# A change to a kernel

A Trainium2 kernel in Tile. Each change is traced through the code before it is run; then its result is given, and at the end why.

## The inputs

From the reference program:

~~~python
D_MODEL = 2048
BATCH = 1
SEQ = 256
DEPTH = 2
N_MEM = 256
N_A_LAYERS = DEPTH // 2
N_B_LAYERS = DEPTH - N_A_LAYERS
GLA_HEADS = 4
GLA_DK = D_MODEL // 8
GLA_DV = 3 * D_MODEL // 16
GLA_QK_WIDTH = GLA_HEADS * GLA_DK
GLA_V_WIDTH = GLA_HEADS * GLA_DV
GLA_GATE_RANK = 16
GLA_GATE_TAU = 16.0
GLA_CHUNK = 64
FOX_HEADS = 12
FOX_HEAD_DIM = D_MODEL // 16
FOX_WIDTH = FOX_HEADS * FOX_HEAD_DIM
FOX_BLOCK = 128
MEM_HEADS = 4
MEM_HEAD_DIM = D_MODEL // 16
MEM_WIDTH = MEM_HEADS * MEM_HEAD_DIM
A_MIX_WIDTH = GLA_V_WIDTH + MEM_WIDTH
B_MIX_WIDTH = FOX_WIDTH + MEM_WIDTH
A_IN_WIDTH = 2 * GLA_QK_WIDTH + GLA_V_WIDTH + GLA_GATE_RANK + GLA_V_WIDTH + MEM_WIDTH
B_IN_WIDTH = FOX_WIDTH + MEM_WIDTH
FFN_HIDDEN = 11 * D_MODEL // 4
CONV_WIDTH = 3
EPS = 1e-6
kernel_name = 'hybrid_gla_fox_yoco_block'
_drawn_inputs = setup_inputs
def setup_inputs(seed: int = 0) -> dict:
    key = jax.random.key(seed)
    ks = jax.random.split(key, 24)
    def nrm(k, shape, scale):
        return jax.random.normal(k, shape, jnp.float32) * scale
    out_scale = (2.0 * DEPTH) ** -0.5
    return {
        'x': nrm(ks[0], (BATCH, SEQ, D_MODEL), 1.0),
        'mem': nrm(ks[1], (BATCH, N_MEM, D_MODEL), 1.0),
        'norm_mix': 1.0 + nrm(ks[2], (DEPTH, D_MODEL), 0.02),
        'norm_ffn': 1.0 + nrm(ks[3], (DEPTH, D_MODEL), 0.02),
        'norm_mem': 1.0 + nrm(ks[4], (D_MODEL,), 0.02),
        'norm_final': 1.0 + nrm(ks[5], (D_MODEL,), 0.02),
        'mem_w_kv': nrm(ks[6], (DEPTH, D_MODEL, 2 * MEM_WIDTH), D_MODEL ** -0.5),
        'gla_w_in': nrm(ks[7], (N_A_LAYERS, D_MODEL, A_IN_WIDTH), D_MODEL ** -0.5),
        'gla_w_gate_up': nrm(ks[8], (N_A_LAYERS, GLA_GATE_RANK, GLA_QK_WIDTH), GLA_GATE_RANK ** -0.5),
        'gla_b_gate': 1.0 + nrm(ks[9], (N_A_LAYERS, GLA_QK_WIDTH), 0.5),
        'gla_norm': 1.0 + nrm(ks[10], (N_A_LAYERS, GLA_V_WIDTH), 0.02),
        'gla_w_out': nrm(ks[11], (N_A_LAYERS, A_MIX_WIDTH, D_MODEL), A_MIX_WIDTH ** -0.5 * out_scale),
        'fox_kv_norm': 1.0 + nrm(ks[12], (D_MODEL,), 0.02),
        'fox_w_kv': nrm(ks[13], (D_MODEL, 2 * FOX_WIDTH + FOX_HEADS), D_MODEL ** -0.5),
        'fox_b_f': 3.0 + nrm(ks[14], (FOX_HEADS,), 1.0),
        'fox_w_in': nrm(ks[15], (N_B_LAYERS, D_MODEL, B_IN_WIDTH), D_MODEL ** -0.5),
        'fox_w_out': nrm(ks[16], (N_B_LAYERS, B_MIX_WIDTH, D_MODEL), B_MIX_WIDTH ** -0.5 * out_scale),
        'ffn_w_up': nrm(ks[17], (DEPTH, D_MODEL, 2 * FFN_HIDDEN), D_MODEL ** -0.5),
        'ffn_conv_w': nrm(ks[18], (DEPTH, CONV_WIDTH, 2 * FFN_HIDDEN), CONV_WIDTH ** -0.5),
        'ffn_conv_b': nrm(ks[19], (DEPTH, 2 * FFN_HIDDEN), 0.01),
        'ffn_w_down': nrm(ks[20], (DEPTH, FFN_HIDDEN, D_MODEL), FFN_HIDDEN ** -0.5 * out_scale),
    }
def setup_inputs(seed=0):
    import zlib
    import numpy as np
    out = dict(_drawn_inputs(seed))
    spreads = {}
    factors = {'norm_mix': 4.762,
     'norm_ffn': 4.94,
     'norm_mem': 8.0,
     'norm_final': 2.743,
     'gla_norm': 8.0,
     'fox_kv_norm': 8.0,
     'ffn_conv_b': 8.0}
    for name, (base, spread) in spreads.items():
        noise = np.random.default_rng([zlib.crc32(name.encode()), seed]).standard_normal(out[name].shape)
        drawn = base * np.exp(spread * noise) if base else spread * noise
        out[name] = __import__('jax').numpy.asarray(drawn.astype(out[name].dtype))
    for name, factor in factors.items():
        out[name] = (out[name] * factor).astype(out[name].dtype)
    return out
~~~

## The kernel

This version passes the check below. Parts that the changes do not touch are left out, as marked.

~~~python
import math
from contextlib import ExitStack
import numpy as np
import concourse.bacc as bacc
import concourse.bass as bass
import concourse.tile as tile
from concourse import mybir
from concourse._compat import with_exitstack
from concourse.bass_utils import run_bass_kernel_spmd
F32 = mybir.dt.float32
F32R = mybir.dt.float32r
I32 = mybir.dt.int32
AF = mybir.ActivationFunctionType
ALU = mybir.AluOpType
PSUM = bass.MemoryType.PSUM
P = 128
T = 256
D = 2048
KC = D // P
HID = 5632
EPS = 1e-6
GLA_H, DK, DV = 4, 256, 384
FOX_H, HD = 12, 128
MEM_H = 4
RANK = 16
TAU = 16.0
BIG = 1e30
PARTS = ((0, 16), (16, 32), (32, 44))
LEVELS = (64, 16, 4)
VERSIONS = ((0, 48), (48, 32), (80, 16))
NVER = 96
NUNIT = 1024
AHEAD = 300
OG_EARLY = 2
WARM = 9
FV_PARTS = ((0, 376), (376, 764), (764, 1152), (1152, 1536))
G_Q, G_K, G_V = 0, 1024, 2048
G_R = G_V + GLA_H * DV
G_OG = G_R + RANK
G_MQ = G_OG + GLA_H * DV
F_K, F_V, F_L = 0, 1536, 3072
def _panels():
    full = list(range(KC))
    out = []
    def fm(key, w, c0, kcs=full, second=None):
        cols = [(c0, 256)] if second is None else [(c0, 128), (second, 128)]
        out.append((key, w, kcs, cols, 4))
    def tm(key, w, c0, n, kcs=full, more=()):
        out.append((key, w, kcs, [(c0, n), *more], 2))
    tm(("mv", 0), ("mem_w_kv", 0), 512, 512)
# ... lines 51 to 67 left out
    def ffn(l):
        for p, (lo, hi) in enumerate(PARTS):
            for j in range(lo, hi):
                fm(("up", l, j), ("ffn_w_up", l), j * P, second=HID + j * P)
            for f in range(4):
                tm(("down", l, p, f), ("ffn_w_down", l), f * 512, 512, list(range(lo, hi)))
# ... lines 74 to 89 left out
def _layout():
    where, off = {}, 0
    for key, _, kcs, cols, per in _panels():
        n = sum(c[1] for c in cols)
        units = []
        for u in range(0, len(kcs), per):
            units.append((off, kcs[u : u + per], n))
            off += P * per * n
        where[key] = units
    return where, off
_GAINS = ("mix0", "mix1", "ffn0", "ffn1", "mem", "kv")
C_GAIN = {g: i * KC for i, g in enumerate(_GAINS)}
G_N = len(_GAINS) * KC
C_GN = 0
C_BG = C_GN + 12
C_BF = C_BG + 8
C_N = C_BF + 1
M_ID, M_ONE, M_FOX, M_SCAN, M_LVL = 0, 128, 256, 512, 768
M_EYE = M_LVL + NVER * len(LEVELS)
M_N = M_EYE + 64
@with_exitstack
def _trunk(ctx: ExitStack, tc: tile.TileContext, xt, xtok, memt, wp, wgu, gns, gfin, cnv, par, msk, out):
    nc = tc.nc
    where, _ = _layout()
    V, S, TE = nc.vector, nc.scalar, nc.tensor
    const = ctx.enter_context(tc.tile_pool(name="const", bufs=1))
    wpool = ctx.enter_context(tc.tile_pool(name="wpool", bufs=4))
    sm = ctx.enter_context(tc.tile_pool(name="small", bufs=2))
    pacc = ctx.enter_context(tc.tile_pool(name="pacc", bufs=4, space=PSUM))
    pwork = ctx.enter_context(tc.tile_pool(name="pwork", bufs=1, space=PSUM))
    gains = const.tile([P, G_N], F32, name="gains")
    part = const.tile([P, C_N], F32, name="part")
    mask = const.tile([P, M_N], F32, name="mask")
    ident = mask[:, M_ID : M_ID + P]
# ... lines 124 to 126 left out
    def gain(name, i):
        c = C_GAIN[name] + i
        return gains[:, c : c + 1]
    onesr = const.tile([P, P], F32R, name="onesr")
    nc.gpsimd.memset(onesr.bitcast(F32), 1.0)
    eps = const.tile([P, 1], F32, name="eps")
    nc.gpsimd.memset(eps, EPS)
    x = [const.tile([P, 2, 512], F32, name=f"x{f}") for f in range(4)]
    bufA = [const.tile([P, 2, T], F32R, name=f"A{i}", tag=f"A{i}") for i in range(KC)]
    bufB = [const.tile([P, 2, T], F32R, name=f"B{i}", tag=f"B{i}") for i in range(KC)]
    mk = [const.tile([P, MEM_H, T], F32, name=f"mk{l}", tag=f"mk{l}") for l in range(2)]
    mv = [const.tile([P, 2, MEM_H * HD], F32, name=f"mv{l}", tag=f"mv{l}") for l in range(2)]
    with tc.high_priority(offset=2 * AHEAD):
        V.memset(bufB[KC - 1].bitcast(F32), 0.0)
        warm = pwork.tile([P, 512], F32, name="ps_o", tag="o", bufs=1)
        for i in range(WARM):
            TE.matmul(warm, bufB[KC - 1][:, 0, :P], bufB[KC - 1], start=i == 0, stop=i == WARM - 1)
    loads, casts, ends = [], [], []
    def work(tag, bufs=1):
        return pwork.tile([P, 512], F32, name="ps_" + tag, tag=tag, bufs=bufs)
    def split_unit(unit, pool=wpool, pieces=1, before=None):
        off, kcs, n = unit
        w = len(kcs) * n
        with tc.high_priority(offset=AHEAD):
            raw = wpool.tile([P, NUNIT], F32, name="raw", tag="raw", bufs=4)
            hi = pool.tile([P, NUNIT], F32R, name="whi", tag="whi", bufs=4 if pool is wpool else 3)
            lo = pool.tile([P, NUNIT], F32R, name="wlo", tag="wlo", bufs=4 if pool is wpool else 3)
            src = wp[off : off + P * w].rearrange("(p n) -> p n", p=P)
            for i in range(pieces):
                s = slice(i * w // pieces, (i + 1) * w // pieces)
                loads.append(nc.sync.dma_start(raw[:, s], src[:, s]))
            for i in range(pieces):
                s = slice(i * w // pieces, (i + 1) * w // pieces)
                if before is not None:
                    before(i)
                casts.append(S.activation(hi[:, s], raw[:, s], AF.Copy))
                V.tensor_tensor(lo[:, s], raw[:, s], hi[:, s].bitcast(F32), ALU.subtract)
        return hi, lo
    def proj_fm(key, src, evac, between=None):
        panels_fm([key], src, [evac], [(0, 0, 0), (0, 1, 0), (0, 0, 1), (0, 1, 1), (0, 2, 1), (0, 3, 1), (0, 2, 0),
                                       (0, 3, 0)], between)
    def three_fm(keys, src, evacs):
        head = [(u, low) for u, low in ((0, 0), (1, 0), (0, 1), (1, 1), (2, 1), (2, 0))]
        panels_fm(keys, src, evacs, [(p, *t) for p in range(3) for t in head]
                  + [(0, 3, 1), (0, 3, 0), (1, 3, 0), (1, 3, 1), (2, 3, 1), (2, 3, 0)])
    def panels_fm(keys, src, evacs, turns, between=None):
        units = [where[key] for key in keys]
        acc = [[work("s", 2) if p == 1 else pacc.tile([P, 512], F32, name="acc", tag="acc") for _ in range(2)]
               for p in range(len(keys))]
        base = min(min(u[1]) for u in units[0])
        ready = {}
        for at, (p, u, low) in enumerate(turns):
# ... lines 179 to 184 left out
            for j, kc in enumerate(units[p][u][1]):
                both = src[kc - base]
                for c in range(2):
# ... lines 188 to 190 left out
                    else:
                        mm = TE.matmul(acc[p][c], w[:, s], both, start=u == j == 0, stop=end and j == 3)
            if end:
                ends.append(mm)
                with tc.high_priority(offset=2 * AHEAD if len(keys) > 1 and p == 0 else 0):
                    for c in range(2):
                        evacs[p](c, acc[p][c])
    def whole(a):
        t = sm.tile([P, T], F32, name="part1", tag="part1")
        S.activation(t, a[:, T:], AF.Copy)
        r = sm.tile([P, T], F32, name="wholes", tag="wholes")
        V.tensor_tensor(r, a[:, :T], t, ALU.add)
        return r
    def proj_tm(key, src, evac, spare=None, first=None):
        units = where[key]
        n = units[0][2]
        base = min(min(u[1]) for u in units)
        acc = [pacc.tile([P, 512], F32, name="acc", tag="acc") for _ in range(2)]
        ahead = 0 if spare is None else 4
        ready = {}
        end = len(units) - 1
        for i in range(len(units) + ahead):
            turns = [(b, u) for b, u in ((0, i), (1, i - ahead)) if 0 <= u <= end]
            if i <= end:
                if first is not None:
                    ready[i] = first(i, units[i])
                else:
                    ready[i] = split_unit(units[i], pool=wpool if spare is None or i < 3 else spare)
            passes = [(b, u, low) for low in range(2) for b, u in turns]
            if any(u == end for _, u in turns):
                passes.sort(key=lambda t: t[0])
            steps = [(*t, j) for t in passes for j in range(len(units[t[1]][1]))]
            if first is not None and i == 0:
                steps.sort(key=lambda t: t[3])
            for b, u, low, j in steps:
                kcs = units[u][1]
                w = ready[u][low][:, j * n : (j + 1) * n]
                for part in range(2 - low):
                    mm = TE.matmul(acc[b][:, :n], src[kcs[j] - base][:, part, b * P : (b + 1) * P], w,
                                   start=u == 0 and low == part == j == 0,
                                   stop=u == end and low == 1 and j == len(kcs) - 1)
                if u == end and low and j == len(kcs) - 1:
                    ends.append(mm)
                    evac(b, acc[b][:, :n])
    def turned(pool, bank, width, col, parts=False):
        t = pool.tile([P, T], F32, name="narrow", tag="tmp", bufs=5)
        nc.gpsimd.memset(t, 0.0)
        def take(b, a):
            o = [t[:, b * P + i : b * P + i + width] for i in (0, 32, 64)]
            if not parts:
                S.activation(o[0], a, AF.Copy, scale=col[:, b : b + 1])
                return
            for i in range(2):
                S.activation(o[i].bitcast(F32R), a, AF.Copy, scale=col[:, b : b + 1])
            V.scalar_tensor_tensor(o[2], a, col[:, b : b + 1], o[0], ALU.mult, ALU.subtract)
        def turn():
            for b in range(2):
                bs = slice(b * P, (b + 1) * P)
                TE.transpose(bank[:, bs], t[:, bs], ident)
            return bank[:, :T]
        return take, turn
    def split(dst, i, src, g=None):
        hi, lo = dst[i][:, 0, :], dst[i][:, 1, :]
        if g is None:
            S.activation(hi, src, AF.Copy)
            V.tensor_tensor(lo, src, hi.bitcast(F32), ALU.subtract)
        else:
            S.activation(hi, src, AF.Copy, scale=g)
            V.scalar_tensor_tensor(lo, src, g, hi.bitcast(F32), ALU.mult, ALU.subtract)
    def split_turned(dst, i, z, name):
        g = gain(name, i)
        hi, lo = (dst[i][:, part, :].rearrange("p (b q j) -> p b q j", b=2, q=4) for part in range(2))
        src = z[:, :, i % 4].rearrange("p q b j -> p b q j")
        S.activation(hi, src, AF.Copy, scale=g)
        for b in range(2):
            V.scalar_tensor_tensor(lo[:, b], src[:, b], g, hi[:, b].bitcast(F32), ALU.mult, ALU.subtract)
    class Norm:
        def __init__(self, n, tag="x"):
            self.n, self.tag = n, tag
            self.acc = self.y = self.r = None
        def add(self, src):
            sq = sm.tile([P, T], F32, name="sq", tag="sq", bufs=2)
            S.activation(sq, src, AF.Square)
            if self.acc is None:
                self.acc = sq
            else:
                acc = sm.tile([P, T], F32, name="ssq", tag="ssq", bufs=2)
                V.tensor_tensor(acc, self.acc, sq, ALU.add)
                self.acc = acc
        def mean(self):
            ps = work("t")
            for b in range(2):
                bs = slice(b * P, (b + 1) * P)
                TE.matmul(ps[:, bs], self.acc[:, bs], ones, start=True, stop=True)
            v = sm.tile([P, 2], F32, name="nv", tag="nv")
            V.tensor_scalar(v, ps[:, 0 : P + 1 : P], 1.0 / self.n, EPS, ALU.mult, ALU.add)
            return v
        def newton(self, y, v, times):
            t = sm.tile(list(y.shape), F32, name="nt", tag="nt" + str(y.shape[1]))
            for _ in range(times):
                V.tensor_tensor(t, y, y, ALU.mult)
                V.tensor_tensor(t, t, v, ALU.mult)
                V.tensor_scalar(t, t, -0.5, 1.5, ALU.mult, ALU.add)
                V.tensor_tensor(y, y, t, ALU.mult)
        def col(self):
            if self.y is None:
                v = self.mean()
                if self.tag == "o":
                    self.y = sm.tile([P, 2], F32, name="ny", tag="nyo")
# ... lines 300 to 303 left out
                i1 = sm.tile([P, 2], I32, name="ni", tag="ni")
                V.tensor_scalar(i1, v.bitcast(I32), 1, None, ALU.arith_shift_right)
                self.y = sm.tile([P, 2], F32, name="ny", tag="ny" + self.tag)
# ... lines 307 to 309 left out
        def row(self):
            if self.r is None:
                y = self.col()
                y2 = [sm.tile([P, 2, 1], F32R, name=f"y{i}", tag=f"y{i}") for i in range(2)]
                V.tensor_copy(y2[0], y.unsqueeze(2))
                V.tensor_tensor(y2[1], y.unsqueeze(2), y2[0].bitcast(F32), ALU.subtract)
                pr = work("t")
                for i, yi in enumerate(y2):
                    dg = sm.tile([P, 2, P], F32R, name="dg", tag="sq", bufs=2)
                    V.tensor_tensor(dg, ident.unsqueeze(1).to_broadcast([P, 2, P]),
                                    yi.bitcast(F32).to_broadcast([P, 2, P]), ALU.mult)
                    self.spread = TE.matmul(pr[:, :T], onesr, dg, start=i == 0, stop=i == 1)
                self.r = sm.tile([P, T], F32, name="row", tag="rowx" if self.tag == "x" else "row",
                                 bufs=2 if self.tag == "x" else 1)
                self.made = S.activation(self.r, pr[:, :T], AF.Copy)
            return self.r
    class StreamNorm(Norm):
        def __init__(self):
            super().__init__(D)
            self.sums = sm.tile([P, 2, 8], F32, name="sums", tag="sums")
        def add(self, f, b):
            for i in range(2):
                sq = sm.tile([P, T], F32, name="sq", tag="sq", bufs=2)
                S.activation(sq, x[f][:, b, i * T : (i + 1) * T], AF.Square,
                             accum_out=self.sums[:, b, 2 * f + i : 2 * f + i + 1])
        def mean(self):
            s = sm.tile([P, 2], F32, name="nm", tag="nm")
            V.tensor_reduce(s, self.sums, axis=mybir.AxisListType.X, op=ALU.add)
            v = sm.tile([P, 2], F32, name="nv", tag="nv")
            V.tensor_scalar(v, s, 1.0 / D, EPS, ALU.mult, ALU.add)
            return v
    def place(buf, i, name, dtype=F32R):
        return const.tile([P, 2, T], dtype, name=f"{name}{i}", tag=f"{buf}{i}")
    def move(dst, src, on_act=lambda q, c: False):
        for q in range(4):
            for c in range(4):
                (nc.scalar if on_act(q, c) else nc.sync).dma_start(
                    dst[32 * c : 32 * (c + 1), q], src[32 * q : 32 * (q + 1), c])
    def some(q, c):
        return c == 1 or c == 3 and q < 2
    def halves(dst, src):
        S.activation(dst[0], src, AF.Copy)
        V.tensor_tensor(dst[1], src, dst[0].bitcast(F32), ALU.subtract)
    def mem_parts(l, buf):
        kv = [[place(buf, 2 * i + h, f"kv{l}") for h in range(2)] for i in range(4)]
        for i in range(2):
            halves(kv[i], mk[l][:, 2 * i : 2 * i + 2, :])
            halves(kv[2 + i], mv[l][:, i, :].rearrange("p (a t) -> p a t", t=T))
        return kv
    def in_parts(out, lhs, rhs, first=True, last=True):
        for i, (a, b) in enumerate(((0, 0), (0, 1), (1, 0))):
            TE.matmul(out, lhs[a], rhs[b], start=first and i == 0, stop=last and i == 2)
    def mem_softmax(pool, kv, q, hd, b):
        ps = work("s", 2)
        in_parts(ps[:, :T], [t[:, b * P : (b + 1) * P] for t in q], [t[:, hd % 2, :] for t in kv[hd // 2]])
        mn = sm.tile([P, 1], F32, name="mn", tag="mn", bufs=4)
        V.tensor_reduce(mn, ps[:, :T], axis=mybir.AxisListType.X, op=ALU.min)
        p = pool.tile([P, T], F32, name="p", tag="tmp", bufs=5)
        rs = sm.tile([P, 1], F32, name="rs", tag="rs", bufs=4)
        S.activation(p, ps[:, :T], AF.Exp, bias=mn, scale=-1.0, accum_out=rs)
        shares(p, rs)
        return p
    def shares(p, rsum):
        rc = sm.tile([P, 1], F32, name="rc", tag="rc", bufs=4)
        V.reciprocal(rc, rsum)
        V.tensor_scalar(p, p, rc, None, ALU.mult)
    def turn_blocks(p, pt):
        for j, c in enumerate(pt):
            TE.transpose(c, p[:, j * P : (j + 1) * P], ident)
    def mem_product(kv, hd, pts):
        po = work("o")
        for j in range(2):
            vj = [t.rearrange("p a t -> p (a t)")[:, hd * HD : (hd + 1) * HD] for t in kv[2 + j]]
            in_parts(po[:, :T], vj, [t[:, j * T : (j + 1) * T] for t in pts], j == 0, j == 1)
        return po[:, :T]
    def mem_attention(pool, kv, q, hd, dst):
        q2 = [pool.tile([P, T], F32R, name="mqp", tag="tmp", bufs=5) for _ in range(2)]
        halves(q2, q)
        pt = work("t")
        for b in range(2):
            turn_blocks(mem_softmax(pool, kv, q2, hd, b), [pt[:, j * T + b * P : j * T + (b + 1) * P] for j in range(2)])
        pts = [pool.tile([P, 512], F32R, name="pts", tag="ed", bufs=2) for _ in range(2)]
        halves(pts, pt)
        split(dst, 12 + hd, mem_product(kv, hd, pts))
    def mem_scores(pool, kv, q, hd, y):
        q2 = [pool.tile([P, T], F32R, name="mqp", tag="tmp", bufs=5) for _ in range(2)]
        halves(q2, q)
        for b in range(2):
            p = mem_softmax(pool, kv, q2, hd, b)
            V.transpose(y[:, :, hd % 2, :, b, :], p.rearrange("p (k c i) -> p c k i", c=4, i=32))
    def by_blocks(t):
        return t.rearrange("p (q h k b j) -> p q h k b j", q=4, h=2, k=2, b=2)
    def split_blocks(dst, i, ps):
        hi, lo = (dst[i][:, part, :].rearrange("p (b q j) -> p b q j", b=2, q=4) for part in range(2))
        src = ps.rearrange("p (q b j) -> p b q j", q=4, b=2)
        S.activation(hi, src, AF.Copy)
        V.tensor_tensor(lo, src, hi.bitcast(F32), ALU.subtract)
    def mem_values(pool, kv, pair, z, dst):
        for hd in range(2 * pair, 2 * pair + 2):
            pts = [pool.tile([P, 512], F32R, name="pts", tag="ed", bufs=2) for _ in range(2)]
            halves([t.rearrange("p (k q n) -> p k q n", k=2, q=4) for t in pts],
                   z[:, :, hd % 2].rearrange("p q k b j -> p k q (b j)"))
            split_blocks(dst, 12 + hd, mem_product(kv, hd, pts))
    nrm = Norm(D, "m")
    nx = StreamNorm()
    with tc.tile_pool(name="load", bufs=1) as lp:
        mraw = [lp.tile([P, KC + 4 * T], F32, name=f"mt{i}") for i in range(4)]
        mt = [t[:, KC:].rearrange("p (c t) -> p c t", t=T) for t in mraw]
        def first_unit(u, unit):
            g, half = divmod(u, 2)
            at = KC + 2 * half * T
            with tc.high_priority(offset=AHEAD):
                if u == 0:
                    for s in (slice(0, at + T), slice(at + T, at + 2 * T)):
                        nc.scalar.dma_start(mraw[0][:, s], memt[0, :, s])
                    S.preload_act_table_set("natural_log_exp_and_others")
                else:
                    nc.sync.dma_start(mraw[g][:, at : at + 2 * T], memt[g, :, at : at + 2 * T])
            def chunk(i):
                for c in ((i,) if u == 0 else range(2)):
                    split(bufA, 2 * u + c, mt[g][:, 2 * half + c, :], mraw[0][:, 2 * u + c : 2 * u + c + 1])
            ready = split_unit(unit, pieces=2 if u == 0 else 1, before=chunk)
            if u == 3:
                nc.sync.dma_start(gains, gns)
                nc.sync.dma_start(mask[:, :M_FOX], msk[:, :M_FOX])
            return ready
        def mk_out(l, j):
            def evac(c, a):
                V.tensor_tensor(mk[l][:, 2 * j + c, :], whole(a), nrm.row(), ALU.mult)
            return evac
        def mv_out(l):
            return lambda b, a: S.activation(mv[l][:, b, :], a, AF.Copy, scale=nrm.col()[:, b : b + 1])
        def squares():
            sq, acc = [lp.tile([P, 4, T], F32, name=n) for n in ("sq4", "ssq4")]
            with tc.issue_after(casts[-1].ins):
                for g in range(4):
                    S.activation(sq if g else acc, mt[g], AF.Square)
                    if g:
                        V.tensor_tensor(acc, acc, sq, ALU.add)
            V.tensor_tensor(acc[:, :2, :], acc[:, :2, :], acc[:, 2:, :], ALU.add)
            V.tensor_tensor(acc[:, 0, :], acc[:, 0, :], acc[:, 1, :], ALU.add)
            nrm.acc = acc[:, 0, :]
            with tc.high_priority(offset=AHEAD):
                nrm.row()
# ... lines 454 to 457 left out
        xf = [lp.tile([P, T], F32, name=f"xf{i}") for i in range(KC)]
# ... lines 459 to 477 left out
    def gla(nx):
        h, mix = bufB, bufA
        with tc.tile_pool(name="gla", bufs=1) as gp:
# ... lines 481 to 485 left out
            glr = gp.tile([P, T], F32R, name="glr")
            def values(hd):
                return gp.tile([P, 2, DV], F32, name="gv", tag="gv", bufs=2)
            v0 = values(0)
            take, turn = turned(gp, work("t"), RANK, nx.col(), True)
            def first_values(b, a):
                S.activation(v0[:, b, :], a[:, :DV], AF.Copy, scale=nx.col()[:, b : b + 1])
                take(b, a[:, DV:])
                if b:
                    S.activation(glr, turn(), AF.Copy)
            proj_tm(("gv", 0), h, first_values)
            kv = mem_parts(0, "A")
            ys = [const.tile([P, MEM_H * T], F32, name=f"y{i}", tag=tag) for i, tag in enumerate(("mk0", "mv0"))]
            later = gp.tile([P, 9, T], F32, name="later")
            zs = [by_blocks(later[:, 4 * i : 4 * i + 4].rearrange("p a t -> p (a t)")) for i in range(2)]
            def take_mq(j):
                def evac(c, a):
                    q = gp.tile([P, T], F32, name="mq", tag="tmp", bufs=5)
                    V.scalar_tensor_tensor(q, whole(a), -(HD ** -0.5), nx.row(), ALU.mult, ALU.mult)
                    mem_scores(gp, kv, q, 2 * j + c, by_blocks(ys[j]))
                    if c:
                        move(zs[j], by_blocks(ys[j]), some)
                proj_fm(("mq", 0, j), h, evac)
            for j in range(2):
                take_mq(j)
            lent = const.tile([P, MEM_H, T], F32, name="att", tag="mk0").rearrange("p f t -> p (f t)")
# ... lines 512 to 514 left out
            gdd0 = const.tile([P, 2, MEM_H * HD], F32, name="gdd0", tag="mv0").rearrange("p b n -> p (b n)")
            gdd0 = gdd0[:, : 8 * NVER].rearrange("p (a n) -> p a n", n=NVER)
            def gates(hd):
                bc = gp.tile([P, 2, T], F32, name="bc", tag="bc", bufs=2)
                raw = gp.tile([P, DK], F32, name="wgraw", tag="wgraw")
                nc.sync.dma_start(raw, wgu[hd])
                wg = gp.tile([P, DK], F32R, name="wg", tag="wg")
                S.activation(wg, raw, AF.Copy)
                V.tensor_tensor(wg[32:64], raw[32:64], wg[32:64].bitcast(F32), ALU.subtract)
                for c in range(2):
# ... lines 525 to 528 left out
                    e = gp.tile([P, T], F32, name="ge", tag="tmp", bufs=5)
# ... lines 530 to 532 left out
                    mz = gp.tile([P, T], F32, name="gm", tag="tmp", bufs=5)
# ... lines 534 to 537 left out
            def core(hd, q, k, bc, ahead):
                at = att[hd % 2]
                e1 = gp.tile([P, 2, T], F32, name="ge1", tag="ed", bufs=2)
                d1 = gp.tile([P, 2, T], F32, name="gd1", tag="ed", bufs=2)
                q1, k1 = gq1, gk1
                et = sm.tile([P, 2, 2], F32, name="get", tag="get")
# ... lines 544 to 557 left out
                for li, B in enumerate(LEVELS):
                    H = B // 4
                    dd = gp.tile([P, 8, NVER], F32, name="gdd", tag="gdd", bufs=2) if li else gdd0
# ... lines 561 to 566 left out
                    if H > 1:
                        kt = ks[li % 2]
                        de = gp.tile([P, 2, T], F32, name="gde", tag="ed", bufs=2)
# ... lines 570 to 616 left out
                for li, B in enumerate(LEVELS):
                    H = B // 4
# ... lines 619 to 643 left out
            def scale(hd, nrm, os, _):
                for j, o in enumerate(os):
                    f = C_GN + 3 * hd + j
                    V.scalar_tensor_tensor(o, o, part[:, f : f + 1], nrm.row(), ALU.mult, ALU.mult)
            def take_og(j):
                def evac(c, a):
                    i = 2 * j + c
                    mix[i] = place("A", i, "mix")
                    g = gp.tile([P, T], F32, name="gate", tag="tmp", bufs=5)
                    V.tensor_tensor(g, whole(a), nx.row(), ALU.mult)
                    S.activation(g, g, AF.Silu)
                    V.tensor_tensor(g, g, on[i], ALU.mult)
                    split(mix, i, g)
                proj_fm(("og", j), h, evac)
            for hd in range(GLA_H):
                bc = gates(hd)
                q = gp.tile([P, 2, T], F32, name="gq", tag="gq", bufs=2)
                k = gp.tile([P, 2, T], F32, name="gk", tag="gk", bufs=2)
# ... lines 662 to 688 left out
    def fox(nx, vt, stash):
        hk, hq, mix = bufB, bufA, bufB
        with (
            tc.tile_pool(name="fox", bufs=1) as fp,
            tc.tile_pool(name="foxd", bufs=1, space=bass.MemoryType.DRAM) as dp,
        ):
            cdram = dp.tile([FOX_H, T], F32, name="cdram")
            kt = fp.tile([P, FOX_H, T], F32, name="fkt")
            def fk_out(j):
                return lambda c, a: V.tensor_tensor(kt[:, 2 * j + c, :], whole(a), nx.row(), ALU.mult)
            three_fm([("fk", j) for j in range(3)], hk, [fk_out(j) for j in range(3)])
            for j in range(6):
                if j > 2:
                    proj_fm(("fk", j), hk, fk_out(j))
                for i in range(2 * j, 2 * j + 2):
                    split_turned(hq, i, stash[i // 4], "mix1")
            cs = fp.tile([P, T], F32, name="fc")
            cc = fp.tile([P, 2, FOX_H], F32, name="fcc")
            take, turn = turned(fp, work("s", 2), FOX_H, nx.col())
            def forget():
                fl = turn()
                bias = part[:, C_BF : C_BF + 1]
                e = fp.tile([P, T], F32, name="fe", tag="tmp", bufs=5)
                S.activation(e, fl, AF.Abs, bias=bias)
                S.activation(e, e, AF.Exp, scale=-1.0)
                S.activation(e, e, AF.Ln, bias=1.0)
                mz = fp.tile([P, T], F32, name="fm", tag="tmp", bufs=5)
                V.tensor_scalar(mz, fl, bias, 0.0, ALU.add, ALU.min)
                V.tensor_tensor(mz, mz, e, ALU.subtract)
                V.tensor_tensor_scan(cs, ones[:, 0:1].to_broadcast([P, T]), mz, 0.0, ALU.mult, ALU.add)
                pc = work("t")
                for b in range(2):
                    TE.transpose(pc[:, b * P : (b + 1) * P], cs[:, b * P : (b + 1) * P], ident)
                V.tensor_copy(cc, pc[:, :T].rearrange("p (b h) -> p b h", b=2)[:, :, :FOX_H])
            for j, (lo, hi) in enumerate(FV_PARTS):
                def fv_out(b, a, j=j, lo=lo, hi=hi):
                    S.activation(vt[:, b, lo:hi], a[:, : hi - lo], AF.Copy, scale=nx.col()[:, b : b + 1])
                    if j == 0:
                        take(b, a[:, hi - lo :])
                        if b:
                            forget()
                proj_tm(("fv", j), hk, fv_out)
            kv = mem_parts(1, "B")
            def take_mq(j):
                def evac(c, a):
                    q = fp.tile([P, T], F32, name="mq", tag="tmp", bufs=5)
                    held.append(V.scalar_tensor_tensor(q, whole(a), -(HD ** -0.5), nx.row(), ALU.mult, ALU.mult))
                    mem_attention(fp, kv, q, 2 * j + c, mix)
                proj_fm(("mq", 1, j), hq, evac)
            held = []
            for j in range(2):
                take_mq(j)
            nc.sync.dma_start(cdram, cs[:FOX_H, :])
            def attend(hd, q):
                pb = fp.tile([P, T], F32, name="cb", tag="cb", bufs=3)
                nc.sync.dma_start(pb, cdram[hd : hd + 1, :].to_broadcast([P, T]))
                dm = fp.tile([P, 3 * P], F32, name="dm", tag="dm", bufs=2)
                with tc.issue_after(held[-1].ins):
                    V.scalar_tensor_tensor(dm[:, :P], pb[:, :P], cc[:, 0, hd : hd + 1], foxmask[:, P:],
                                           ALU.subtract, ALU.add)
                    V.scalar_tensor_tensor(dm[:, P:], pb[:, :T], cc[:, 1, hd : hd + 1], foxmask,
                                           ALU.subtract, ALU.add)
                ps = work("s", 2)
                TE.matmul(ps[:, :P], q[:, :P], kt[:, hd, :P], start=True, stop=True)
                TE.matmul(ps[:, P : 3 * P], q[:, P:], kt[:, hd, :], start=True, stop=True)
                pt = work("t")
                for b in range(2):
                    n = (b + 1) * P
                    s = slice(b * P, b * P + n)
                    lg = fp.tile([P, T], F32, name="lg", tag="tmp", bufs=5)
                    mn = sm.tile([P, 1], F32, name="mn", tag="mn", bufs=4)
                    V.tensor_tensor_reduce(lg[:, :n], ps[:, s], dm[:, s], 1.0, 3e38, ALU.add, ALU.min, mn)
                    rs = sm.tile([P, 1], F32, name="rs", tag="rs", bufs=4)
                    S.activation(lg[:, :n], lg[:, :n], AF.Exp, bias=mn, scale=-1.0, accum_out=rs)
                    shares(lg[:, :n], rs)
                    turn_blocks(lg, [pt[:, j * T + (b - j) * P : j * T + (b - j + 1) * P] for j in range(b + 1)])
                pts = fp.tile([P, 3 * P], F32, name="fpt", tag="fpt", bufs=2)
                S.activation(pts, pt[:, : 3 * P], AF.Copy)
                po = work("o")
                hs = slice(hd * HD, (hd + 1) * HD)
                TE.matmul(po[:, :T], vt[:, 0, hs], pts[:, :T], start=True, stop=False)
                TE.matmul(po[:, P:T], vt[:, 1, hs], pts[:, T:], start=False, stop=True)
                if hd < 8:
                    mix[hd] = place("B", hd, "mix")
                split(mix, hd, po[:, :T])
            def take_q(j):
                def evac(c, a):
                    q = fp.tile([P, T], F32, name="fq", tag="fq", bufs=3)
                    V.scalar_tensor_tensor(q, whole(a), -(HD ** -0.5), nx.row(), ALU.mult, ALU.mult)
                    attend(2 * j + c, q)
                proj_fm(("fq", j), hq, evac)
            for j in range(6):
                take_q(j)
    def add_out(key, src, then=None, spare=None, last=None):
        for f in range(4):
            def evac(b, a, f=f):
                V.tensor_tensor(x[f][:, b, :], x[f][:, b, :], a, ALU.add)
                if then is not None:
                    then(f, b)
            proj_tm((*key, f), src, last if f == 3 and last is not None else evac, spare if f == 3 else None)
    def ffn(l, nx, h, m, then, spare=None, last=None):
        with tc.tile_pool(name=f"ffn{l}", bufs=1) as fp:
            cw = fp.tile([P, 4 * 88], F32, name="cw")
            nc.sync.dma_start(cw, cnv[l])
            us = [fp.tile([P, T + 2], F32, name=f"u{i}") for i in range(4)]
            for u in us:
                nc.gpsimd.memset(u[:, :2], 0.0)
            turn = [0]
            for p, (lo, hi) in enumerate(PARTS):
                def up_out(j, i):
                    cv = {}
                    def evac(c, a):
                        u = us[turn[0] % 4]
                        turn[0] += 1
                        V.tensor_tensor(u[:, 2:], whole(a), nx.row(), ALU.mult)
                        col = (c * 44 + j) * 4
                        w = [cw[:, col + n : col + n + 1] for n in range(4)]
                        r = fp.tile([P, T], F32, name=f"cv{c}", tag=f"cv{c}", bufs=3)
                        S.activation(r, u[:, 2:], AF.Identity, bias=w[3], scale=w[2])
                        V.scalar_tensor_tensor(r, u[:, 1 : T + 1], w[1], r, ALU.mult, ALU.add)
                        V.scalar_tensor_tensor(r, u[:, :T], w[0], r, ALU.mult, ALU.add)
                        cv[c] = r
                        if c == 1:
                            S.activation(cv[0], cv[0], AF.Silu)
                            V.tensor_tensor(r, cv[0], r, ALU.mult)
                            split(m, i, r)
                    return evac
                first = 0
                if p == 0:
                    first = 3
                    three_fm([("up", l, j) for j in range(3)], h, [up_out(j, j) for j in range(3)])
                for j in range(lo + first, hi):
                    proj_fm(("up", l, j), h, up_out(j, j - lo))
                end = p == len(PARTS) - 1
                add_out(("down", l, p), m, then if end else None, spare if end else None, last if end else None)
    def preparing(name, dst, pool, kept=None, second=None):
        n = StreamNorm()
        blocks = {}
        def then(f, b):
            n.add(f, b)
            with tc.high_priority(offset=AHEAD if f == 3 else 0):
                if b == 0:
                    blocks[f] = pool.tile([P, 4, 4, 2, 32], F32, name="blk", tag="blk", bufs=2)
                y = blocks[f]
                V.transpose(y[:, :, :, b, :], x[f][:, b, :].rearrange("p (k c i) -> p c k i", c=4, i=32))
                if b == 0:
                    return
                if kept is None:
                    z = pool.tile([P, 4, 4, 2, 32], F32, name="turn", tag="turn", bufs=2)
                else:
                    z = kept[f] if f < 3 else pool.tile([P, 4, 4, 2, 32], F32, name="turn", tag="blk", bufs=2)
                move(z, y)
                for k in range(4):
                    split_turned(dst, 4 * f + k, z, name)
            if f == 3:
                with tc.high_priority(offset=AHEAD):
                    n.row()
            if f == 3 and second is not None:
                for k in range(4):
                    split_turned(bufA, 4 * f + k, z, second)
        return n, then
    gla(nx)
    with tc.tile_pool(name="turn0", bufs=1) as tp:
        n, then = preparing("ffn0", bufB, tp)
        add_out(("wo", 0), bufA, then)
    with tc.tile_pool(name="stash", bufs=1) as st:
        vt = st.tile([P, 2, FOX_H * HD], F32, name="fvt")
        turned3 = vt.rearrange("p b t -> p (b t)").rearrange("p (f q k b j) -> p f q k b j", f=3, q=4, k=4, b=2)
        turned3 = [turned3[:, f] for f in range(3)]
        with tc.tile_pool(name="turn1", bufs=1) as tp:
            n2, then = preparing("kv", bufB, tp, turned3, "mix1")
            ffn(0, n, bufB, bufA, then)
        fox(n2, vt, turned3)
    with tc.tile_pool(name="turn2", bufs=1) as tp:
        n, then = preparing("ffn1", bufA, tp)
        add_out(("wo", 1), bufB, then)
    fin = StreamNorm()
    with tc.tile_pool(name="store", bufs=1) as op:
        gf = op.tile([P, D], F32, name="gf")
        nc.sync.dma_start(gf, gfin.to_broadcast([P, D]))
        junk = op.tile([P, 1], F32, name="junk")
        def then(f, b):
            fin.add(f, b)
            if f == 0 and b == 0:
                S.activation(junk, fin.sums[:, 0, 0:1], AF.Sqrt)
            V.tensor_tensor(x[f][:, b, :], x[f][:, b, :], gf[:, f * 512 : (f + 1) * 512], ALU.mult)
        def last(b, a):
            part = sm.tile([P, 1], F32, name="fp", tag="fp")
            V.tensor_reduce(part, fin.sums[:, b, :6], axis=mybir.AxisListType.X, op=ALU.add)
            V.tensor_scalar(part, part, 1.0 / D, EPS, ALU.mult, ALU.add)
            v = sm.tile([P, 2], F32, name="fv", tag="fv")
            for i in range(2):
                s = slice(i * T, (i + 1) * T)
                V.tensor_tensor(x[3][:, b, s], x[3][:, b, s], a[:, s], ALU.add)
                sq = sm.tile([P, T], F32, name="sq", tag="sq", bufs=2)
                S.activation(sq, x[3][:, b, s], AF.Square, accum_out=fin.sums[:, b, 6 + i : 7 + i])
            for i in range(2):
                V.scalar_tensor_tensor(v[:, i : i + 1], fin.sums[:, b, 6 + i : 7 + i], 1.0 / D,
                                       v[:, 0:1] if i else part, ALU.mult, ALU.add)
            v = v[:, 1:2]
            r = sm.tile([P, 1], F32, name="root", tag="root")
            S.activation(r, v, AF.Sqrt)
            V.reciprocal(r, r)
            c = sm.tile([P, 1], F32, name="fc", tag="fc")
# ... lines 893 to 895 left out
            for f, lo, hi in ((0, 0, T), (1, 0, 512), (0, T, 512), (2, 0, 512), (3, 0, 512)):
                t = x[f][:, b, lo:hi]
                if f == 1:
                    S.activation(t, t, AF.Copy, scale=r)
                elif f < 3:
                    V.tensor_scalar(t, t, r, None, ALU.mult)
                else:
                    V.scalar_tensor_tensor(t, t, r, gf[:, 3 * 512 :], ALU.mult, ALU.mult)
                (nc.scalar if f == 1 else nc.sync).dma_start(out[b, :, f * 512 + lo : f * 512 + hi], t)
        ffn(1, n, bufA, bufB, then, op, last)
def _constants():
    m = np.zeros((P, M_N), np.float32)
# ... lines 908 to 912 left out
    for li, B in enumerate(LEVELS):
# ... lines 914 to 919 left out
def _chunked(v):
    return np.asarray(v, np.float32).reshape(-1, P).T
def kernel(**inputs):
    a = {n: np.asarray(v) for n, v in inputs.items()}
    where, size = _layout()
    wp = np.empty((size,), np.float32)
    for key, (name, idx), kcs, cols, per in _panels():
# ... lines 927 to 962 left out
    aps = [nc.dram_tensor(n, v.shape, mybir.dt.from_np(v.dtype), kind="ExternalInput").ap()
           for n, v in arrays.items()]
    aps.append(nc.dram_tensor("out", (2, P, D), F32, kind="ExternalOutput").ap())
# ... lines 966 to 971 left out
~~~

## The check

Each version is built for the chip and then run in the instruction-level simulator with its race detector on. The run must end, and the outputs must be finite and agree with the reference within bounds. A version can fail by a data race, a semaphore race, a deadlock, NaN or inf, wrong values, a read of memory that it has not written, or a refusal by the build. The simulator fills memory that was never written with NaN and refuses most reads of bytes that still belong to an earlier tile. Tile gives a tile its slot at its first write; tiles of one tag take their slots in the order in which the code first writes them, while other ready work may be reordered; a deadlock over slots is found when the kernel is built. The race detector takes semaphore waits and drains, with what follows from them, as order. Queue order serves between TensorE's matmuls and transposes, except in the row-tile case below; on another engine it does not order a compute instruction's write after an earlier compute instruction's read, whatever the distance. It also counts as data races, when nothing orders them, two engines on one PSUM bank and 32-partition quadrant, reads included; two matmuls from different row tiles of one tiling mode into one bank and quadrant; and two Pool instructions in which different Q7 cores both read or both write the same 16 partitions, the cores being counted from each operand's start partition. A wait on an engine's compute instruction covers its earlier compute instructions. Most reads of SBUF or PSUM bytes last written under another tensor's name are refused, padding included.

## Change 1, to the kernel above

~~~diff
--- before.py
+++ after.py
@@ -232,6 +232,31 @@
                 if u == end and low and j == len(kcs) - 1:
                     ends.append(mm)
                     evac(b, acc[b][:, :n])
+    def panel_tm(key, src, evac):
+        units = where[key]
+        n = units[0][2]
+        base = min(min(u[1]) for u in units)
+        acc = []
+        end = len(units) - 1
+        def step(i):
+            if i == 0:
+                acc.extend(pacc.tile([P, 512], F32, name="acc", tag="acc") for _ in range(2))
+            ready = split_unit(units[i])
+            passes = [(b, low) for low in range(2) for b in range(2)]
+            if i == end:
+                passes.sort()
+            for b, low in passes:
+                for j, kc in enumerate(units[i][1]):
+                    for part in range(2 - low):
+                        mm = TE.matmul(acc[b][:, :n], src[kc - base][:, part, b * P : (b + 1) * P],
+                                       ready[low][:, j * n : (j + 1) * n], start=i == low == part == j == 0,
+                                       stop=i == end and low == 1 and j == len(units[i][1]) - 1)
+                if i == end and low:
+                    ends.append(mm)
+                    evac(b, acc[b][:, :n])
+        return step
+    def add_to(f):
+        return lambda b, a: V.tensor_tensor(x[f][:, b, :], x[f][:, b, :], a, ALU.add)
     def turned(pool, bank, width, col, parts=False):
         t = pool.tile([P, T], F32, name="narrow", tag="tmp", bufs=5)
         nc.gpsimd.memset(t, 0.0)
@@ -345,6 +370,12 @@
             for c in range(4):
                 (nc.scalar if on_act(q, c) else nc.sync).dma_start(
                     dst[32 * c : 32 * (c + 1), q], src[32 * q : 32 * (q + 1), c])
+    def move_far(pool, dst, src, n):
+        far = pool.tile([P, 4 * T], F32, name="far", tag="far", bufs=2)
+        nc.sync.dma_start(far[:, : 4 * n], src[:, : 4 * n])
+        blocks = far[:, : 4 * n].rearrange("(q i) (c n) -> c i q n", q=4, c=4)
+        for c in range(4):
+            nc.sync.dma_start(dst[32 * c : 32 * (c + 1), : 4 * n].rearrange("i (q n) -> i q n", q=4), blocks[c])
     def some(q, c):
         return c == 1 or c == 3 and q < 2
     def halves(dst, src):
@@ -373,24 +404,12 @@
         rc = sm.tile([P, 1], F32, name="rc", tag="rc", bufs=4)
         V.reciprocal(rc, rsum)
         V.tensor_scalar(p, p, rc, None, ALU.mult)
-    def turn_blocks(p, pt):
-        for j, c in enumerate(pt):
-            TE.transpose(c, p[:, j * P : (j + 1) * P], ident)
     def mem_product(kv, hd, pts):
         po = work("o")
         for j in range(2):
             vj = [t.rearrange("p a t -> p (a t)")[:, hd * HD : (hd + 1) * HD] for t in kv[2 + j]]
             in_parts(po[:, :T], vj, [t[:, j * T : (j + 1) * T] for t in pts], j == 0, j == 1)
         return po[:, :T]
-    def mem_attention(pool, kv, q, hd, dst):
-        q2 = [pool.tile([P, T], F32R, name="mqp", tag="tmp", bufs=5) for _ in range(2)]
-        halves(q2, q)
-        pt = work("t")
-        for b in range(2):
-            turn_blocks(mem_softmax(pool, kv, q2, hd, b), [pt[:, j * T + b * P : j * T + (b + 1) * P] for j in range(2)])
-        pts = [pool.tile([P, 512], F32R, name="pts", tag="ed", bufs=2) for _ in range(2)]
-        halves(pts, pt)
-        split(dst, 12 + hd, mem_product(kv, hd, pts))
     def mem_scores(pool, kv, q, hd, y):
         q2 = [pool.tile([P, T], F32R, name="mqp", tag="tmp", bufs=5) for _ in range(2)]
         halves(q2, q)
@@ -729,15 +748,46 @@
                             forget()
                 proj_tm(("fv", j), hk, fv_out)
             kv = mem_parts(1, "B")
-            def take_mq(j):
+            ys = [const.tile([P, MEM_H * T], F32, name=f"y{l}", tag=f"mk{l}") for l in range(2)]
+            zs = [const.tile([P, MEM_H * T], F32, name=f"z{l}", tag=f"mv{l}") for l in range(2)]
+            zs.append(fp.tile([P, 6 * P], F32, name="z2"))
+            PAIRS, BEHIND = 8, 3
+            def narrow(t):
+                return t[:, : 6 * P].rearrange("p (q h n j) -> p q h n j", q=4, h=2, n=3)
+            def values(pair):
+                z = zs[pair % 3]
+                if pair < 2:
+                    mem_values(fp, kv, pair, by_blocks(z), mix)
+                    return
+                z = narrow(z)
+                for hd in range(2 * pair - 4, 2 * pair - 2):
+                    zh = z[:, :, hd % 2]
+                    po = work("o")
+                    hs = slice(hd * HD, (hd + 1) * HD)
+                    TE.matmul(po[:, :T], vt[:, 0, hs], zh[:, :, :2, :].rearrange("p q n j -> p q (n j)"),
+                              start=True, stop=False)
+                    TE.matmul(po[:, :T].rearrange("p (q n j) -> p q n j", q=4, n=2)[:, :, 1, :], vt[:, 1, hs],
+                              zh[:, :, 2, :], start=False, stop=True)
+                    if hd < 8:
+                        mix[hd] = place("B", hd, "mix")
+                    split_blocks(mix, hd, po[:, :T])
+            def take(pair, head):
                 def evac(c, a):
+                    if c == 0 and pair >= BEHIND:
+                        values(pair - BEHIND)
+                    head(c, a)
+                    if c:
+                        move_far(dp, zs[pair % 3], ys[pair % 2], T if pair < 2 else 6 * 32)
+                proj_fm(("mq", 1, pair) if pair < 2 else ("fq", pair - 2), hq, evac)
+            def mem_head(pair):
+                def head(c, a):
                     q = fp.tile([P, T], F32, name="mq", tag="tmp", bufs=5)
                     held.append(V.scalar_tensor_tensor(q, whole(a), -(HD ** -0.5), nx.row(), ALU.mult, ALU.mult))
-                    mem_attention(fp, kv, q, 2 * j + c, mix)
-                proj_fm(("mq", 1, j), hq, evac)
+                    mem_scores(fp, kv, q, 2 * pair + c, by_blocks(ys[pair % 2]))
+                return head
             held = []
-            for j in range(2):
-                take_mq(j)
+            for pair in range(2):
+                take(pair, mem_head(pair))
             nc.sync.dma_start(cdram, cs[:FOX_H, :])
             def attend(hd, q):
                 pb = fp.tile([P, T], F32, name="cb", tag="cb", bufs=3)
@@ -751,7 +801,7 @@
                 ps = work("s", 2)
                 TE.matmul(ps[:, :P], q[:, :P], kt[:, hd, :P], start=True, stop=True)
                 TE.matmul(ps[:, P : 3 * P], q[:, P:], kt[:, hd, :], start=True, stop=True)
-                pt = work("t")
+                y = narrow(ys[hd // 2 % 2])
                 for b in range(2):
                     n = (b + 1) * P
                     s = slice(b * P, b * P + n)
@@ -761,28 +811,30 @@
                     rs = sm.tile([P, 1], F32, name="rs", tag="rs", bufs=4)
                     S.activation(lg[:, :n], lg[:, :n], AF.Exp, bias=mn, scale=-1.0, accum_out=rs)
                     shares(lg[:, :n], rs)
-                    turn_blocks(lg, [pt[:, j * T + (b - j) * P : j * T + (b - j + 1) * P] for j in range(b + 1)])
-                pts = fp.tile([P, 3 * P], F32, name="fpt", tag="fpt", bufs=2)
-                S.activation(pts, pt[:, : 3 * P], AF.Copy)
-                po = work("o")
-                hs = slice(hd * HD, (hd + 1) * HD)
-                TE.matmul(po[:, :T], vt[:, 0, hs], pts[:, :T], start=True, stop=False)
-                TE.matmul(po[:, P:T], vt[:, 1, hs], pts[:, T:], start=False, stop=True)
-                if hd < 8:
-                    mix[hd] = place("B", hd, "mix")
-                split(mix, hd, po[:, :T])
-            def take_q(j):
-                def evac(c, a):
+                    V.transpose(y[:, :, hd % 2, b : 2 * b + 1, :],
+                                lg[:, :n].rearrange("p (k c i) -> p c k i", c=4, i=32))
+            def head_of(pair):
+                def head(c, a):
                     q = fp.tile([P, T], F32, name="fq", tag="fq", bufs=3)
                     V.scalar_tensor_tensor(q, whole(a), -(HD ** -0.5), nx.row(), ALU.mult, ALU.mult)
-                    attend(2 * j + c, q)
-                proj_fm(("fq", j), hq, evac)
-            for j in range(6):
-                take_q(j)
-    def add_out(key, src, then=None, spare=None, last=None):
-        for f in range(4):
+                    attend(2 * pair - 4 + c, q)
+                return head
+            for pair in range(2, PAIRS):
+                take(pair, head_of(pair))
+            left = range(PAIRS - BEHIND, PAIRS)
+            steps = [panel_tm(("wo", 1, f), mix, add_to(f)) for f in range(2)]
+            for f in range(2):
+                for u in range(5):
+                    steps[f](u)
+                    if (f, u) in ((0, 4), (1, 2), (1, 4)):
+                        values(left[2 * f + u // 4 - (f == 1)])
+            for f in range(2):
+                for u in range(5, 8):
+                    steps[f](u)
+    def add_out(key, src, then=None, spare=None, last=None, first=0):
+        for f in range(first, 4):
             def evac(b, a, f=f):
-                V.tensor_tensor(x[f][:, b, :], x[f][:, b, :], a, ALU.add)
+                add_to(f)(b, a)
                 if then is not None:
                     then(f, b)
             proj_tm((*key, f), src, last if f == 3 and last is not None else evac, spare if f == 3 else None)
@@ -861,7 +913,10 @@
         fox(n2, vt, turned3)
     with tc.tile_pool(name="turn2", bufs=1) as tp:
         n, then = preparing("ffn1", bufA, tp)
-        add_out(("wo", 1), bufB, then)
+        for f in range(2):
+            for b in range(2):
+                then(f, b)
+        add_out(("wo", 1), bufB, then, first=2)
     fin = StreamNorm()
     with tc.tile_pool(name="store", bufs=1) as op:
         gf = op.tile([P, D], F32, name="gf")
~~~

### Trace

1. Hunks in order.
   - `panel_tm`: stepwise twin of `proj_tm`. It takes two `pacc` banks at step 0 and one weight unit per step. `add_to(f)` adds into `x[f]`.
   - `move_far`: DRAM tile tag "far" (bufs 2), one store of `src`, then four loads back.
   - `turn_blocks` and `mem_attention` are removed.
   - fox: `ys` on tags mk0/mk1, `zs` on mv0/mv1 plus `z2` (3072 B), and `values`, `take`, `mem_head` replace `take_mq`.
   - `attend`: block transposes by Vector into `ys`; `pts` with its tag "fpt" is removed, and the product moves into `values`.
   - tail of fox: `steps` for wo panels 0 and 1, interleaved with `values`. `add_out` gains `first`.
   - main: `then(f, b)` called for f = 0, 1, then `add_out(..., first=2)`.

2. Does `panel_tm` accumulate like `proj_tm`? At i = 0 the passes are (0,0), (1,0), (0,1), (1,1). `start` needs `i == low == part == j == 0`, so there is one start per bank. Low = 0 gives parts 0 and 1 (hi weight by both parts), low = 1 gives part 0. At the last step the passes sort to b = 0 with both lows, then b = 1, and the stop is on low 1, last j. Each panel has its own pair of banks, so the starts do not clear each other's bits. This matches the Trainium skill's PSUM page: `first_mm` clears a 2 KiB bank over the quadrants written.

3. PSUM count: `pacc` 4, "s" 2, "t" 1, "o" 1 is 8 banks. Panels 0 and 1 together hold all 4 `pacc` banks. Between their steps only `values` runs, and it takes "o". Panel 2 comes after both have ended, so the banks alone raise no block.

4. `move_far` mapping: `far` row 32q+i, column c·n+m goes to dst row 32c+i, column q·n+m. The old `move` did `dst[32c.., q] <- src[32q.., c]`, the same map. The DRAM view carries the partition blocking, while both SBUF sides keep partitions in dim 0. The DRAM tile is written by one DMA and read by four, and Tile tracks those. For pairs from 2 on n = 192, so 768 columns are written and 768 read; no unwritten padding is read.

5. `attend` transposes: for b = 0, `b : 2 * b + 1` is 0:1 and lg has 128 columns, k = 1. For b = 1 it is 1:3 and lg has 256 columns, k = 2. Both shapes are [P, 4, k, 32]. Every one of the three n slots is written for both heads before the move. In `values`, slots 0 and 1 meet `vt[:, 0]`, and slot 2 meets `vt[:, 1]` into output columns n = 1, that is query block 1. This is the causal pattern of the removed code. The second product lands on columns the first already wrote, so it adds.

6. Names and slots of `ys` and `zs`: `mem_parts(1, "B")` reads `mk[1]`, `mv[1]` before `ys[1]`, `zs[1]` take those tags. `ys[0]` and `zs[0]` follow gla's tiles in mk0 and mv0, whose uses end in gla. `zs[pair % 3]` for pair 3 is `zs[0]`; `values(0)` is traced at c = 0 of pair 3, ahead of the move at c = 1. Pair 4 overwrites `zs[1]` after `values(1)`, pair 7 overwrites it after `values(4)`. These reuses are in order.

7. Which pairs get `values`? In `take`, `pair >= BEHIND` calls `values(pair - BEHIND)`: pairs 3, 4, 5, 6, 7 give 0, 1, 2, 3, 4. The remaining ones are `left = range(5, 8)` = 5, 6, 7. Run the tail by hand with `left[2 * f + u // 4 - (f == 1)]`:
   - (f, u) = (0, 4): 0 + 1 − 0 = 1, so `left[1]` = 6.
   - (1, 2): 2 + 0 − 1 = 1, so `left[1]` = 6 again.
   - (1, 4): 2 + 1 − 1 = 2, so `left[2]` = 7.
   
   `values(5)` is never called; `values(6)` runs twice. Is there another call? The loops `steps[f](u)` for u = 5..7 contain none. Pair 5 is heads 2·5−4 = 6 and 7.

8. What then stands in `mix[6]` and `mix[7]`? `mix = bufB`, and the only line replacing them in fox is `mix[hd] = place("B", hd, "mix")` inside `values`. It runs for hd 0..5. So the list still holds the tiles that served as `hk[6]` and `hk[7]`. Meanwhile `mem_parts(1, "B")` placed new tiles on B0..B7 without storing them in `bufB`: for i = 3, h = 0 and 1 these are B6 and B7, the halves of `mv[1][:, 1]`, written by `halves(kv[3], ...)`.

9. The wo projection covers 16 chunks in 8 units of two, so it reads `src[6 - base]` and `src[7 - base]`, base being the minimum chunk 0. The unit order is in lines left out of `_panels`. In whichever unit chunk 6 falls, the matmul reads the old `hk[6]` tile. Tags B6 and B7 in `const` have bufs = 1, and a tile's release depends on all its accessors, this late matmul among them.

10. Follow the waits. The first write of `kv[3][0]` waits for the release of the old B6 tile. That release waits for the wo matmuls on chunk 6. Those accumulate in the banks of panels 0 and 1 alongside chunks from other units. Chunks 12 to 15 are written by `mem_values`, whose `mem_product` reads `kv[2 + j]` for j = 1, which is `kv[3]`. Chunks 0 to 5 lie in mix tiles on B0..B5, which can take their slots only once the kv tiles there have had their last reads. Those kv tiles include the K parts (i = 0, 1) and the V parts (i = 2), which feed the same memory attention.

11. Could chunk 6 be read with none of that ahead of it? Only if its unit came ahead of those chunks' units in every panel using it. Even then the release also needs the reads by panels 2 and 3, which can take a `pacc` bank only after panel 0 or panel 1 has evacuated one of its own. Those two need chunks 12 to 15, hence `kv[3]`. The cycle holds for any unit order: kv[3] write → release of old B6 → wo reads in panels 2 and 3 → end of panels 0 and 1 → chunk 12 → kv[3].

12. Remaining places, briefly. Second `values(6)`: heads 8 and 9 are at hd ≥ 8, so no `place`; it rewrites the same tiles with the same values. If the unit order were plain ascending, heads 8 and 9 could also be read before writing; that order is unseen and not needed. `then(f, b)` in main after fox reads the completed `x[0]`, `x[1]`, and `blocks[f]` is set at b = 0. `add_out` calls `add_to(f)(b, a)`, same arithmetic.

13. Weighing: the skipped pair 5 is certain from printed indices. Its values would be wrong numbers if the program ever ran. The slot cycle on B6/B7 comes first, when the build assigns slots, and depends on no timing. The forecast is a deadlock found at the build, with wrong values as the lesser alternative.

Verdict before the run: it deadlocks (chance of passing: 2 in 100).

### Result

The version deadlocked.

~~~text
DeadlockException: Deadlock detected!
Tile kv16_13149 (needed by I-13157, InstActivation from kernel.py::382) is waiting for a slot of tag 'B6' of pool 'const' (bufs=1); all of that tag's slots are held by B6_103.
Tile z1_13162 (needed by I-13496, InstDMACopy from kernel.py::378) is waiting for a slot of tag 'mv1' of pool 'const' (bufs=1); all of that tag's slots are held by mv1_116.
Tile pts_13764 (needed by I-13766, InstActivation from kernel.py::382) is waiting for a slot of tag 'ed' of pool 'fox' (bufs=2); all of that tag's slots are held by pts_13751, pts_13752.
Tile whi_14624 (needed by I-14627, InstActivation from kernel.py::162) is waiting for a slot of tag 'whi' (without tag= or offset=, a tile's tag is its name) of pool 'wpool' (bufs=4); all of that tag's slots are held by whi_14552, whi_14570, whi_14588, whi_14606.
Tile raw_14717 (needed by I-14720, InstDMACopy from kernel.py::157) is waiting for a slot of tag 'raw' (without tag= or offset=, a tile's tag is its name) of pool 'wpool' (bufs=4); all of that tag's slots are held by raw_14623, raw_14653, raw_14671, raw_14689.
If the tiles on a line above must be live at the same time, raise bufs= for their tag or give some of them another tag.
  line 1021, in kernel: with tile.TileContext(nc, schedule_with_timeline_sim=True) as tc:
~~~

## Trying a fix

Steps 7 to 11 found it: `kv16_13149`, first written at kernel.py::382, waits for tag 'B6', held by `B6_103`, because `values(5)` is never called. `z1_13162`, waiting on `mv1_116`, follows through `kv[3]`. The index must give 0, 1, 2 at its three stops.

~~~diff
--- before.py
+++ after.py
@@ -828,5 +828,5 @@
                     steps[f](u)
                     if (f, u) in ((0, 4), (1, 2), (1, 4)):
-                        values(left[2 * f + u // 4 - (f == 1)])
+                        values(left[2 * f + u // 4 - 1])
             for f in range(2):
                 for u in range(5, 8):
~~~

The three stops now give pairs 5, 6 and 7, so `mix[6]` and `mix[7]` are replaced before steps 5 to 7, and old B6 and B7 are last read inside fox. No tag or bank is added. The main risk is the unseen unit order: the first five wo units must be likely chunks 12 to 15 and 0 to 5, the ten ready then. An ascending order would read chunk 6 too early. The hidden remainder looks sound, so passing is likely. Chance of passing: 82 in 100.

The patched version passed the check.

The run confirms that with pairs 5, 6 and 7 at the three stops no slot cycle is left, and that values and races are within the check; it was not run on a chip. The patch cures the fault and gives up no part of the change. Which chunks the first five `wo` units hold was a guess at left-out lines. The pass bears out the guessed set, since a chunk of pairs 5 to 7 read before its `values` call would have given wrong values or the slot deadlock again; it does not show the order within the set.

## Why change 1 failed

The rule is Tile's: a tile keeps its slot until every accessor is done, and in a tag with bufs=1 the next tile's first write waits for that. A list entry that is not replaced and is still read later therefore gives the old tile late readers. Before the change, `take_q` ran for all six pairs and `attend` itself reached `mix[hd] = place("B", hd, "mix")` for every head below 8, so no index could skip one.

On a chip. The build stops while the instructions are being ordered, so no program exists and nothing reaches a chip.

The trace in hindsight. Step 7 decided it, and steps 8 to 11 reached the blocked tile that the message names. Step 11 avoided needing the unit order in the left-out lines of `_panels` by going through panels 2 and 3, provided that all panels read all 16 chunks, which likely holds but rests on left-out lines too. The doubt in step 12 about heads 8 and 9 being read too early is not settled by the failing run. The patched version calls `values(6)` only at (1, 2), later than the first call in the failing version, and passed, so those chunks stand in a later unit than the first five. The wrong numbers forecast in step 13 for a running program were never seen, as the build stopped first.

To carry over. When deferred calls are picked by index arithmetic, list every pair (or item) the loop reaches; a skipped call that also replaces a list entry leaves later code reading the old tile, and in a bufs=1 tag that read can hold the slot against a tile that must be written earlier.
